# A change to a kernel

A Trainium2 kernel in raw Bass. Each change is traced through the code before it is run; then its result is given, and at the end why.

## The inputs

From the reference program:

~~~python
D_MODEL = 1024
BATCH = 1
SEQ = 256
DEPTH = 1
LRU_WIDTH = 512
LRU_BLOCKS = 8
LRU_BD = LRU_WIDTH // LRU_BLOCKS
LRU_C = 8.0
CONV_W = 4
DIFF_HEADS = 4
DIFF_HD = 64
DIFF_QBLK = 128
SWA_HEADS = 8
SWA_KV_HEADS = 2
SWA_GROUP = SWA_HEADS // SWA_KV_HEADS
SWA_HD = 64
WINDOW = 128
SWA_BLK = WINDOW
N_BRANCHES = 3
BRANCH_WIDTH = 512
REL_BUCKETS = 32
REL_MAX_DIST = 128
N_ATTN_HEADS = DIFF_HEADS + SWA_HEADS
N_EXPERTS = 32
TOP_K = 4
D_FF = 1024
SWIGLU_LIMIT = 7.0
SWIGLU_ALPHA = 1.702
MOE_BLK = 128
NORM_EPS = 1e-6
NEG_INF = -1e30
IN_SPLITS = (LRU_WIDTH, LRU_WIDTH,
             DIFF_HEADS * 2 * DIFF_HD, DIFF_HEADS * 2 * DIFF_HD, DIFF_HEADS * 2 * DIFF_HD,
             SWA_HEADS * SWA_HD, SWA_KV_HEADS * SWA_HD, SWA_KV_HEADS * SWA_HD,
             N_BRANCHES * D_MODEL)
IN_WIDTH = sum(IN_SPLITS)
MEM_LEN = 256
SSM_WIDTH = 512
SSM_GROUP = 16
SSM_GROUPS = SSM_WIDTH // SSM_GROUP
SSM_STATE = 64
DSA_HEADS = 8
DSA_HEAD_DIM = 64
IDX_HEADS = 4
IDX_DIM = 64
def setup_inputs(seed=0):
    out = dict(first_inputs(seed))
    for name, value in second_inputs(seed + 1).items():
        if name != "x":
            out[name + "_2"] = value
    return out
def setup_inputs(seed=0):
    import zlib
    import numpy as np
    out = dict(_drawn_inputs(seed))
    spreads = {}
    factors = {'norm_mix': 3.009,
     'lru_ba': 8.0,
     'lru_bx': 8.0,
     'diff_qnorm': 3.5,
     'diff_knorm': 8.0,
     'diff_subln': 3.221,
     'swa_qnorm': 6.079,
     'swa_knorm': 4.982,
     'swa_sinks': 5.72,
     'b1': 4.225,
     'b2': 5.015,
     'g_mem_2': 8.0,
     'lam_re_2': 200.0,
     'c_re_2': 175.616,
     'g_q_2': 30.292,
     'g_k_2': 28.281,
     'g_qm_2': 8.0,
     'g_km_2': 8.0,
     'b_expert_2': 34.092,
     'lam_im_2': 64.0,
     'log_dt_2': 64.0,
     'b_re_2': 64.0,
     'b_im_2': 64.0,
     'c_im_2': 64.0,
     'w_glu_2': 4.536,
     'g_ffn_2': 6.79,
     'b_group_2': 8.0}
    for name, (base, spread) in spreads.items():
        noise = np.random.default_rng([zlib.crc32(name.encode()), seed]).standard_normal(out[name].shape)
        drawn = base * np.exp(spread * noise) if base else spread * noise
        out[name] = jnp.asarray(drawn.astype(out[name].dtype))
    for name, factor in factors.items():
        out[name] = (out[name] * factor).astype(out[name].dtype)
    return out
~~~

## The kernel

This version passes the check below. Parts that the changes do not touch are left out, as marked.

~~~python
import math
from contextlib import ExitStack
import numpy as np
import concourse.bass as bass
from concourse import mybir
ALU = mybir.AluOpType
ACT = mybir.ActivationFunctionType
F32 = mybir.dt.float32
I32 = mybir.dt.int32
AX = mybir.AxisListType.X
NSLOT = 9
RING = 7
SLOT = 4096
NEG = -1.0e30
LOW = -3.0e38
NE = 32
# ... lines 17 to 43 left out
class Queue:
    def __init__(self, e, sem):
        self.e, self.sem, self.n, self.met = e, sem, 0, {}
    def wait_ge(self, sem, value):
        if self.met.get(id(sem), 0) < value:
            self.e.wait_ge(sem, value)
            self.met[id(sem)] = value
    @property
    def own(self):
        self.wait_ge(self.sem, self.n)
        return self.e
    def __call__(self, ins):
        ins.then_inc(self.sem, 1)
        self.n += 1
        return self.n
    def mark(self):
        return (self.sem, self.n)
def bc(ap, axis, shape):
    return ap.unsqueeze(axis).to_broadcast(shape)
def kpn(w):
    return w.rearrange("(k p) n -> p k n", p=128)
def cut(v, shape):
    if len(shape) == 2:
        return v.rearrange("p (a b) -> p a b", a=shape[0])
    if len(shape) == 3:
        return v.rearrange("p (a b c) -> p a b c", a=shape[0], b=shape[1])
# ... lines 70 to 73 left out
def build(nc, a, out, ctx):
    sem = lambda name: ctx.enter_context(nc.semaphore(name))
    s_pe, s_act, s_dve, s_pool = (sem(n) for n in ("s_pe", "s_act", "s_dve", "s_pool"))
    s_w = [sem(f"s_w{i}") for i in range(NSLOT)]
    s_x, s_c, s_c2, s_cv, s_vr, s_b, s_gb, s_g, s_wa = (
        sem(n) for n in ("s_x", "s_c", "s_c2", "s_cv", "s_vr", "s_b", "s_gb", "s_g", "s_wa"))
    s_rt, s_b1, s_b2, s_pos, s_ssm, s_bc, s_r2, s_out = (
# ... lines 81 to 87 stand in the diff
    small = ctx.enter_context(nc.sbuf_tensor("small", [128, 128], F32))
    psum = ctx.enter_context(nc.psum_tensor("ps", [128, 4096], F32))
    banks = [psum[:, 512 * i:512 * i + 512] for i in range(8)]
    gd = nc.dram_tensor("bias_rows", (12, 384), F32).ap()
    pe, act, dve, pool, got, wts, slot, bank = (Marks(0) for _ in range(8))
    read = Marks((s_pe, 0))
    px, py, psp = Marks(0), Marks(0), Marks(0)
    tables = (pe, act, dve, pool, got, wts, slot, bank, read, px, py, psp)
    def A(off, *shape, part=None):
        n = int(np.prod(shape))
        return cut(ar[:, off:off + n] if part is None else ar[part[0]:part[1], off:off + n], shape)
    def RG_(i, off, *shape):
        n = int(np.prod(shape))
        if i >= RING:
            return A(MORE[i - RING] + off, *shape)
        return cut(ring[:, i * SLOT + off:i * SLOT + off + n], shape)
    def ps(*name):
        return banks[bank[name if len(name) > 1 else name[0]]]
# ... lines 106 to 111 left out
    XV, XNV, YV = A(X, 2, 1024), A(XN, 2, 1024), A(Y, 2, 1024)
# ... lines 113 to 120 left out
    def cols(*shape):
        o = col_at[0]
        col_at[0] += int(np.prod(shape))
        assert col_at[0] <= COL + 512
        return A(o, *shape)
    b_router, sinks, nsink, mod = cols(32), cols(8), cols(8), cols(2, 16)
    A1, A2, cc, sp, spt, halfb = cols(8), cols(8), cols(8), cols(4), cols(4), cols(8)
# ... lines 128 to 135 left out
    rows, row_at = {}, [0]
# ... lines 137 to 148 left out
    for name, _, n in vecs:
        rows[name] = row_at[0]
        row_at[0] += n
    NROW = row_at[0]
    vcol = lambda name, i=0, n=1: VC[:, rows[name] + i:rows[name] + i + n]
# ... lines 154 to 165 left out
    DQ, DK, DV, SQ = (RG_(4, 1024 * i, 2, 512) for i in range(4))
    DQK = RG_(4, 0, 32, 64)
    SQT, SK2, KT2, OTK = RG_(4, 0, 4, 256), RG_(4, 1024, 2, 256), RG_(4, 1536, 2, 256), RG_(4, 3072, 2, 512)
    XR, XC, IG, AA = (RG_(5, 1024 * i, 4, 256) for i in range(4))
    KM, KMJ = RG_(5, 2048, 2, 512), RG_(5, 3072, 2, 512)
    R, GRT = RG_(6, 0, 12, 256), RG_(6, 3072, 4, 256)
# ... lines 172 to 178 left out
    HGB = [A(1024 * i, 8, 128) for i in range(2)]
    ATB = [A(2048 + 1024 * i, 8, 128) for i in range(2)]
# ... lines 181 to 185 left out
    AT2, AC2, YG2 = A(2048, 4, 128), A(3072, 512), A(3584, 1024)
    SB2 = [A(4608 + 256 * i, 2, 128) for i in range(2)]
    SWB2 = A(5120, 1, 2, 128)
    SWT2 = [A(5376 + 256 * i, 1, 256) for i in range(2)]
# ... lines 190 to 205 left out
    TAB = ring[:, 4 * SLOT:6 * SLOT].rearrange("p (j f n) -> p j f n", j=16, f=2)
    LB = [RG_(3, 512 * i, 4, 128) for i in range(2)]
    LC = [RG_(3, 1024 + 512 * i, 4, 128) for i in range(2)]
    BD = [RG_(3, 2048 + 512 * i, 16, 2, 16) for i in range(2)]
    CR, CI = RG_(3, 3072, 4, 128), RG_(3, 3584, 4, 128)
    U, RT, QM = RG_(6, 0, 4, 256), RG_(6, 1024, 2, 896), RG_(6, 2816, 2, 512)
    S5S = ((ring, 3 * SLOT + 2048, 6 * SLOT + 1024), (ar, XN, Y))
    W5 = [[cut(m[:, o:o + 1024], (4, 256)) for o in (o0, o0 + 1024, o1, o1 + 1024)] for m, o0, o1 in S5S]
    YG, SGT = W5[0][2], W5[0][3]
    TC = RG_(6, 3072, 4, 256)
# ... lines 216 to 219 left out
    MSK, RL, VAL, SCO = A(GMo + 960, 2, 256), A(5120, 4, 256), A(GMo + 1472, 256), A(GMo + 1728, 256)
# ... lines 221 to 230 left out
    HALF = lambda h: slice(512 * h, 512 * h + 512)
    TB = lambda tb: slice(128 * tb, 128 * tb + 128)
    def fetcher(q, sems, done, tag=()):
        held, turn, count = [None] * NSLOT, {}, [0] * NSLOT
        def fetch(name, src, *shape, lane):
            k = turn.get(lane, 0)
            turn[lane] = k + 1
            i = lane[k % len(lane)]
            if held[i] is not None:
                q.wait_ge(done, pe[("free",) + held[i]])
                if held[i][0] in ("w1", "w2"):
                    q.wait_ge(s_px, px[("free",) + held[i]])
                    q.wait_ge(s_py, py[("free",) + held[i]])
            q.e.dma_start(RG_(i, 0, *shape), src).then_inc(sems[i], 16)
# ... lines 245 to 253 stand in the diff
        def gate(c):
            fetch(("gate", 1, c), w_in[:, :, 3328 + 512 * c:3840 + 512 * c], 8, 512, lane=d1)
        def branch(n):
            for h in range(2):
                fetch(("br", n, h), kpn(a["w_branch"][0, n])[:, :, HALF(h)], 4, 512, lane=d1)
        fetch(("mem",), a["mem_2"][0].rearrange("(b p) d -> p b d", p=128), 2, 1024, lane=d1)
        for h in range(2):
            fetch(("kv", h), wkv[:, :, HALF(h)], 8, 512, lane=d1)
# ... lines 262 to 264 left out
        for name, c0, n in (("xr", 0, 512), ("gr", 512, 512), ("dq", 1024, 512), ("dk", 1536, 512),
                            ("dv", 2048, 512), ("sq", 2560, 512), ("skv", 3072, 256)):
            fetch((name,), w_in[:, :, c0:c0 + n], 8, n, lane=d1)
# ... lines 268 to 277 left out
        for h in range(2):
            fetch(("wo", 1, h), kpn(a["w_out"][0])[:, :, HALF(h)], 8, 512, lane=d1)
# ... lines 280 to 284 left out
        for u in range(NE):
            w1, w2 = a["w1"][0, u], a["w2"][0, u]
            for c in range(4):
                fetch(("w1", u, c), w1[256 * c:256 * c + 256, :].rearrange("(p r) n -> p r n", r=2), 2, 2048,
                      lane=m1)
            for g in range(2):
                fetch(("w2", u, g), w2[512 * g:512 * g + 512, :].rearrange("(s p r) n -> p s r n", s=2, r=2),
# ... lines 292 to 294 left out
        for name, c0, n in (("kqi", 1024, 452), ("q2", 512, 512), ("qm", 1476, 512)):
            fetch((name,), w_in2[:, :, c0:c0 + n], 8, n, lane=d2)
# ... lines 297 to 302 left out
        q.e.dma_start(BR, a["b_re_2"][0].rearrange("(j q) p h -> (q p) j h", q=2)).then_inc(s_bb, 16)
        q.e.dma_start(BI, a["b_im_2"][0].rearrange("(j q) p h -> (q p) j h", q=2)).then_inc(s_bb, 16)
        fetch(("u",), w_in2[:, :, 0:512], 8, 512, lane=d2)
        q.wait_ge(s_pool, pool["bd"])
        k = 0
        for C, nm in ((CR, "c_re_2"), (CI, "c_im_2")):
            for j in range(4):
                for hf in range(2):
                    p0 = 32 * j + 16 * hf
                    src = a[nm][0].rearrange("(c g) h p -> g h c p", c=4)[2 * j + hf]
                    q.e.dma_start(C[p0:p0 + 16, :, 64 * hf:64 * hf + 64], src).then_inc(s_bc, 16)
                    k += 16
        got["bc"] = k
        def up(n, h, lane):
            w = (a["w_up_ssm_2"], a["w_up_dsa_2"], a["w_up_mem_2"])[n][0]
            fetch(("up", n, h), kpn(w)[:, :, HALF(h)], 4, 512, lane=lane)
        def out2(h, lane):
            fetch(("wo", 2, h), kpn(a["w_out_2"][0])[:, :, HALF(h)], 8, 512, lane=lane)
        for c in range(6):
            fetch(("gate", 2, c), w_in2[:, :, 1988 + 512 * c:2500 + 512 * c], 8, 512, lane=d2)
        up(2, 0, (1,))
        q.wait_ge(s_pe, pe["pv", 2, 11])
        up(2, 1, (7,))
        up(1, 0, (2,))
        up(1, 1, (0,))
        fetch(("glu",), kpn(a["w_glu_2"][0]), 4, 512, lane=(1,))
        up(0, 0, (7,))
# ... lines 330 to 335 stand in the diff
                out2(0, (0,))
                out2(1, (1,))
                q.wait_ge(s_dve, dve["branch", 2, 0])
# ... lines 339 to 351 stand in the diff
        def claim(self, *name, lane=ALL):
            name = name if len(name) > 1 else name[0]
            k = self.turn.get(lane, 0)
            self.turn[lane] = k + 1
            i = lane[k % len(lane)]
            if i in self.held:
                self.t.wait_ge(*read[self.held[i]])
            self.held[i] = name
            bank[name] = i
            return banks[i]
        def weights(self, *name):
            name = self.tag + name
            self.t.wait_ge(self.sems[slot[name]], wts[name])
            return slot[name]
        def free(self, *name):
            pe[("free",) + self.tag + name] = self.t.n
        def sums(self, o, pairs):
            for i, (l, r) in enumerate(pairs):
                ins = self.t.e.matmul(o, l, r, start=(i == 0), stop=(i == len(pairs) - 1))
            return self.t(ins)
# ... lines 372 to 376 left out
    def tensor(t):
        w = Tensor(t, s_w)
# ... lines 379 to 385 left out
    def tensor_ada(t, w, p, h, lane=ALL):
        W = RG_(w.weights("ada", p, h), 0, 8, 512)
# ... lines 388 to 395 left out
    def tensor_ada_out(t, w, p, h, lane=ALL):
# ... lines 397 to 405 left out
    def tensor_start(t, w):
# ... lines 407 to 411 left out
        MX = RG_(w.weights("mem"), 0, 2, 1024)
# ... lines 413 to 420 left out
        for h in range(2):
            W = RG_(w.weights("kv", h), 0, 8, 512)
            for tb in range(2):
                b = w.claim("kv", h, tb)
                pe["kv", h, tb] = w.sums(b[:, :], [(MEMT[:, k, TB(tb)], W[:, k, :]) for k in range(8)])
# ... lines 426 to 431 left out
        pe["gs"] = w.sums(b[0:12, 0:384], [(REL, OH)])
# ... lines 433 to 437 left out
    def tensor_features(t, w, name, src=None, ks=range(8)):
        for k in ks:
            b = w.claim(name, k)
            for tb in range(2):
                ins = t.e.transpose(b[:, TB(tb)], (XNV if src is None else src)[:, tb, TB(k)], ident)
            pe[name, k] = t(ins)
    def tensor_turned(t, w, name, tb, src):
        t.wait_ge(s_dve, dve["scaled", name, tb])
        for g in range(2):
            b = w.claim(name, tb, g)
            for i in range(4):
                ins = t.e.transpose(b[:, TB(i)], src[:, tb, TB(4 * g + i)], ident)
            pe[name, tb, g] = t(ins)
    def proj_f(t, w, name):
        W = RG_(w.weights(name), 0, 8, 512)
        for f in range(4):
            b = w.claim(name, f)
            pe[name, f] = w.sums(b[:, 0:256], [(W[:, k, TB(f)], HV[:, k, :]) for k in range(8)])
        w.free(name)
    def proj_r(t, w, name, n, after=None):
        W = RG_(w.weights(name), 0, 8, n)
        for tb in range(2):
# ... lines 460 to 462 left out
            pe[name, tb] = w.sums(b[:, 0:n], [(HV[:, k, TB(tb)], W[:, k, :]) for k in range(8)])
        w.free(name)
    def gate_half(t, w, blk, i):
        c, tb, half = i // 4, i // 2 % 2, i % 2
        if half == 0:
            w.claim("gate", blk, c, tb, lane=FILL)
        W = RG_(w.weights("gate", blk, c), 0, 8, 512)
# ... lines 470 to 476 left out
    def turned(t, w, name, src, n):
        for c in range(n):
            b = w.claim(name, c, lane=REST)
            for tb in range(2):
                ins = t.e.transpose(b[:, TB(tb)], src[:, tb, TB(c)], ident)
# ... lines 482 to 488 left out
    def tensor_dense1(t, w):
# ... lines 490 to 506 left out
        for c in range(4):
            t.wait_ge(s_dve, dve["xc", c])
            for i, W in enumerate((WA, WX)):
                b = w.claim("lru", c, i)
                pe["lru", c, i] = w.sums(b[:, 0:256], [(W[:, c, :], XC[:, c, :])])
# ... lines 512 to 590 left out
        W = [RG_(w.weights("wo", blk, h), 0, 8, 512) for h in range(2)]
        for tb in range(2):
# ... lines 593 to 601 left out
    TL1, TL2, HL, YL = (4, 5, 6), (3, 4, 5), (0, 1, 2), (6, 7)
# ... lines 603 to 605 left out
        n, met = t.n, dict(t.met)
# ... lines 607 to 609 left out
        t.met = met
    def either(t, x, count, limit, body):
        n, m, met = t.n, x.n, dict(t.met)
# ... lines 613 to 615 left out
        t.met = met
        with t.e.Else():
            if m > 0:
                t.e.wait_ge(x.sem, m)
            t.e.nop().then_inc(x.sem, x.n - m)
# ... lines 621 to 644 left out
    def gather(t, w, m, u, lane):
# ... lines 646 to 651 left out
        t.wait_ge(s_act, act["rows", m])
# ... lines 653 to 657 left out
    def spread(t, w, m, u, lane):
        t.wait_ge(s_act, act["yg", m, u, 0])
        W, G = ((SWT, YG_[0]), (SWT2, YG2))[m - 1]
        for tb in range(2):
            for h in range(2):
                b = w.claim("sp", m, u, 0, tb, h, lane=lane)
                pe["sp", m, u, 0, tb, h] = w.sums(b[:, :], [(W[u % 2][:, 0, TB(tb)], G[:, HALF(h)])])
    def tensor_moe1(t, w):
# ... lines 666 to 670 left out
        for tb in range(2):
# ... lines 672 to 676 left out
        for tb in range(2):
# ... lines 678 to 685 left out
        def spread1(u, count):
            spread(t, w, 1, u, TL1)
            def second_half():
                t.wait_ge(s_act, act["yg", 1, u, 1])
# ... lines 690 to 698 left out
        for u in range(NE):
            HG, AT_ = HGB[u % 2], ATB[u % 2]
# ... lines 701 to 736 left out
            count = counts[u]
# ... lines 738 to 793 left out
        spread1(NE - 1, counts[NE - 1])
    def tensor_dense2(t, w):
        e = t.e
        for tb in range(2):
# ... lines 798 to 804 left out
        def index(tb):
            for pr in range(2):
                for i in range(2):
                    r = slice(64 * i, 64 * i + 64)
                    b = w.claim("ix", tb, pr, i, lane=REST)
                    pe["ix", tb, pr, i] = w.sums(b[:, 0:256], [(QIT[r, pr, TB(tb)], KIT[r, :])])
# ... lines 811 to 814 left out
        index(0)
# ... lines 816 to 819 left out
        index(1)
# ... lines 821 to 837 left out
        def driven(c):
            for jj in range(4):
                r = slice(32 * jj, 32 * jj + 32)
                b = w.claim("bu", c, jj, lane=(2, 3, 4, 5))
                w.sums(b[:, 0:256], [(LB[0][r, c, :], U[r, c, :])])
                pe["bu", c, jj] = w.sums(b[:, 256:512], [(LB[1][r, c, :], U[r, c, :])])
# ... lines 844 to 896 left out
        def up(n, h, lane):
            src = (OSS, OD2, OM)[n]
            W = RG_(w.weights("up", n, h), 0, 4, 512)
            for tb in range(2):
                b = w.claim("up", n, h, tb, lane=lane)
                pe["up", n, h, tb] = w.sums(b[:, :], [(src[:, k, TB(tb)], W[:, k, :]) for k in range(4)])
# ... lines 903 to 923 left out
        t.wait_ge(s_act, act["yg"])
        W = RG_(w.weights("glu"), 0, 4, 512)
        for f in range(4):
            b = w.claim("glu", f)
            pe["glu", f] = w.sums(b[:, 0:256], [(W[:, k, TB(f)], YG[:, k, :]) for k in range(4)])
# ... lines 929 to 933 left out
    def tensor_moe2(t, w):
        e = t.e
        tensor_route(t, w, 2, W36, 36, 32)
        gather(t, w, 2, 0, TL2)
        for u in range(NE // 4):
            HG, AT_ = HGB[u % 2], AT2
            rows = [slice(32 * i, 32 * i + 32) for i in range(4)]
            t.wait_ge(s_act, act["hg", 2, u])
            for nm in ("w_gate_2", "w_up_2"):
                W = [RG_(w.weights(nm, u, i), 0, 8, 512) for i in range(4)]
                b = w.claim(nm, u, lane=HL)
                pe[nm, u] = t(w.quarters(b, [[(HG[:, r, rows[i]], W[i][:, r, :]) for i in range(4)]
                                             for r in range(8)]))
                for i in range(4):
                    w.free(nm, u, i)
            if u > 0:
                spread(t, w, 2, u - 1, TL2)
            if u + 1 < NE // 4:
                gather(t, w, 2, u + 1, TL2)
            t.wait_ge(s_dve, dve["ac2", u])
            b = w.claim("at2", u, lane=TL2)
            for r in range(4):
                ins = e.transpose(b[:, TB(r)], AC2[:, TB(r)], ident)
# ... lines 957 to 969 stand in the diff
    class Region:
        def __init__(self, q, m, sem_):
            self.q = Queue(q.e, sem_)
            self.q.met = dict(q.met)
# ... lines 974 to 981 left out
        def __exit__(self, *exc):
            if exc[0] is None:
                p_pe, p_act, p_dve, _ = past_sems[self.m - 1]
                for s, table in ((p_pe, pe), (p_act, act), (p_dve, dve)):
                    self.q.wait_ge(s, table["past", self.m])
            return self.cond.__exit__(*exc)
    def sync_past1(q):
# ... lines 989 to 995 stand in the diff
                for h in range(2):
                    fetch(("w2", x, h), kpn(a["w2"][0, x])[:, :, HALF(h)], 8, 512, lane=ALL[:7])
# ... lines 998 to 1004 stand in the diff
                for h in range(2):
                    fetch(("down", x, h), kpn(a["w_down_2"][0, x])[:, :, HALF(h)], 4, 512, lane=ALL[:7])
    def down(t, w, m, x, nk, name):
        for h in range(2):
            W = RG_(w.weights(name, x, h), 0, nk, 512)
            for tb in range(2):
                b = w.claim("pd", m, x, h, tb)
                pe["pd", m, x, h, tb] = w.sums(b[:, :], [(AT[x % 2][:, k, TB(tb)], W[:, k, :]) for k in range(nk)])
            w.free(name, x, h)
    def tensor_past1(t):
        pe["end", 1] = t.n
        p_pe, p_act, p_dve, p_w = past_sems[0]
        with Region(t, 1, p_pe) as r:
            w = Tensor(r, p_w, ("past1",))
# ... lines 1019 to 1021 left out
            r.wait_ge(s_pb, 16)
            for x in range(NE):
                for s in range(4):
                    W = RG_(w.weights("w1", x, s), 0, 8, 512)
                    for f in range(2):
                        b = w.claim("p1", x, 2 * s + f)
                        for par in range(2):
                            c0 = 256 * f + par
                            pe["p1", x, 2 * s + f, par] = w.sums(
# ... lines 1031 to 1038 left out
    def tensor_past2(t):
        pe["end", 2] = t.n
        p_pe, p_act, p_dve, p_w = past_sems[1]
        with Region(t, 2, p_pe) as r:
            w = Tensor(r, p_w, ("past2",))
            for x in range(NE):
                for f in range(4):
                    W = [RG_(w.weights(nm, x), 0, 8, 512) for nm in ("w_gate_2", "w_up_2")]
                    b = w.claim("p2", x, f)
                    for i in range(2):
                        pe["p2", x, f, i] = w.sums(b[:, 256 * i:256 * i + 256],
                                                   [(W[i][:, k, TB(f)], HV[:, k, :]) for k in range(8)])
                for nm in ("w_gate_2", "w_up_2"):
                    w.free(nm, x)
                r.wait_ge(p_dve, dve["pa", 2, x])
                down(r, w, 2, x, 4, "down")
            pe["past", 2] = r.n
    def vector_down(v, m, x):
        p_pe = past_sems[m - 1][0]
# ... lines 1058 to 1064 stand in the diff
    def vector_past1(q):
        dve["end", 1] = q.n
        p_pe, p_act, p_dve, p_w = past_sems[0]
        with Region(q, 1, p_dve) as v:
            for c in range(4):
# ... lines 1070 to 1073 left out
            for k in range(8):
                v.wait_ge(p_pe, pe["ph", k])
# ... lines 1076 to 1078 left out
            for x in range(NE):
                for f in range(8):
                    glu, lin, sg = TMP[f % 2]
                    b = ps("p1", x, f)
                    v.wait_ge(p_pe, pe["p1", x, f, 1])
# ... lines 1084 to 1088 left out
                    if x > 1:
                        v.wait_ge(p_pe, pe["pd", 1, x - 2, 1, 1])
# ... lines 1091 to 1094 left out
    def vector_past2(q):
        dve["end", 2] = q.n
        p_pe, p_act, p_dve, p_w = past_sems[1]
        with Region(q, 2, p_dve) as v:
            for x in range(NE):
                for f in range(4):
# ... lines 1101 to 1104 left out
                    if x > 1:
                        v.wait_ge(p_pe, pe["pd", 2, x - 2, 1, 1])
# ... lines 1107 to 1112 left out
    def scalar_past1(q):
        act["end", 1] = q.n
        p_pe, p_act, p_dve, p_w = past_sems[0]
        with Region(q, 1, p_act) as s:
            for x in range(NE):
# ... lines 1118 to 1121 left out
    def scalar_past2(q):
        act["end", 2] = q.n
        p_pe, p_act, p_dve, p_w = past_sems[1]
        with Region(q, 2, p_act) as s:
            for x in range(NE):
                for f in range(4):
                    s.wait_ge(p_pe, pe["p2", x, f, 1])
# ... lines 1129 to 1133 left out
    def vector(v):
        vector_start(v)
        vector_dense1(v)
        vector_moe1(v)
        vector_past1(v)
# ... lines 1139 to 1146 stand in the diff
    def scaled_rows(v, dst, src, r):
        for tb in range(2):
            n = v(v.own.tensor_scalar(dst[:, tb, :], src[:, tb, :], r[:, tb:tb + 1], None, ALU.mult))
        return n
    def scaled_block(v, name, tb, dst, src):
# ... lines 1152 to 1155 left out
        dve["scaled", name, tb] = v(v.own.tensor_scalar(dst[:, tb, :], src[:, tb, :], r, None, ALU.mult))
# ... lines 1157 to 1180 left out
    def turned_v(v, name, dst, n, gain, after=None):
# ... lines 1182 to 1190 left out
    def vector_ada_out(v, p, h):
        v.wait_ge(s_pe, pe["mod", p, h])
        b = ps("mod", p, h)
        if p in (2, 5):
            v.wait_ge(s_gb, 32)
            g = (GM if p == 2 else GF)[:, HALF(h)]
# ... lines 1197 to 1202 left out
    def vector_scale(v, A_, nm, p):
        v(v.own.scalar_tensor_tensor(out=A_, in0=mod[:, p, 8:16], scalar=1.0, in1=vcol(nm, 0, 8),
                                     op0=ALU.add, op1=ALU.mult))
    def vector_start(v):
# ... lines 1207 to 1210 left out
        v(v.own.scalar_tensor_tensor(out=cc, in0=cc, scalar=1.0, in1=craw, op0=ALU.add, op1=ALU.mult))
        v(v.own.tensor_scalar(cc, cc, 0.5, None, ALU.mult))
        dve["cb"] = v(v.own.tensor_copy(CB, bc(cc, 2, [128, 8, 32])))
        MX = RG_(slot["mem",], 0, 2, 1024)
# ... lines 1215 to 1222 left out
        dve["xn"] = scaled_rows(v, XNV, XV, rx)
# ... lines 1224 to 1248 left out
    def vector_constants(v):
# ... lines 1250 to 1252 left out
        v(v.own.tensor_scalar(sp, vcol("lam", 0, 4), -1.0, 0.0, ALU.mult, ALU.max))
        v(v.own.tensor_tensor(sp, sp, spt, ALU.add))
        v(v.own.tensor_scalar(sp, sp, -4.0, None, ALU.mult))
# ... lines 1256 to 1277 left out
    def vector_dense1(v):
# ... lines 1279 to 1292 left out
        v(v.own.scalar_tensor_tensor(out=XR, in0=XR, scalar=1.0, in1=bc(sp, 2, [128, 4, 256]),
                                     op0=ALU.add, op1=ALU.mult))
        dve["rg"] = v.n
        v(v.own.scalar_tensor_tensor(out=XC, in0=IG, scalar=1.0, in1=XC, op0=ALU.add, op1=ALU.mult))
# ... lines 1297 to 1368 left out
        o3, j3 = (z.rearrange("p b (h w) -> p (b h) w", w=128) for z in (OTK, RG_(5, 2048, 2, 512)))
# ... lines 1370 to 1382 left out
        for tb in range(2):
            for h in range(2):
                v.wait_ge(s_pe, pe["wo", 1, tb, h])
                o = XV[:, tb, HALF(h)]
                v(v.own.tensor_tensor(OTMP[h], ps("wo", 1, tb, h)[:, :], GM[:, HALF(h)], ALU.mult))
# ... lines 1388 to 1391 left out
            scaled_block(v, "h2", tb, XS, XV)
    def vector_merge(v, blk, name, order, between):
        first = order[0]
        for n in order:
            for h in range(2):
                v.wait_ge(s_act, act["gate", blk, 5])
                for tb in range(2):
                    G = GATE[2 * n + h][:, tb, :]
                    o = MG[:, tb, HALF(h)]
# ... lines 1401 to 1419 left out
        v(v.own.scalar_tensor_tensor(out=RK, in0=rk, scalar=1.0, in1=SEL[m - 1], op0=ALU.add, op1=ALU.mult))
# ... lines 1421 to 1428 left out
    def vector_select(v, m, u):
# ... lines 1430 to 1443 left out
            four = [z[:, :, 4 * u:4 * u + 4].unsqueeze(3).to_broadcast([128, 2, 4, 32]) for z in (RK, CMB)]
            S = SB2[u % 2].rearrange("p b (x s) -> p b x s", x=4)
            v(v.own.tensor_tensor(S, iota[:, 0:32].unsqueeze(1).unsqueeze(1).to_broadcast([128, 2, 4, 32]), four[0],
                                  ALU.is_equal))
            k = v(v.own.tensor_tensor(SWB2[:, 0].rearrange("p b (x s) -> p b x s", x=4), S, four[1], ALU.mult))
# ... lines 1449 to 1461 stand in the diff
                    v.wait_ge(s_ps, psp[u, tb, h])
                    add(1, tb, h)
        if m == 1:
            n, met = v.n, dict(v.met)
            count = v.e.value_load(flag(u))
            with v.e.If(count > 64):
# ... lines 1468 to 1472 left out
    def vector_moe1(v):
# ... lines 1474 to 1481 left out
        for tb in range(2):
            v(v.own.max(TOP[:, tb, :], E[:, tb, :]))
        dve["nm", 1] = v(v.own.tensor_scalar(NM, TOP[:, :, 0], -1.0, None, ALU.mult))
        v(v.own.memset(TOP[:, :, 4:8], LOW))
        for tb in range(2):
# ... lines 1487 to 1500 left out
        for tb in range(2):
            for h in range(2):
                v.wait_ge(s_pe, pe["y0", tb, h])
                v(v.own.tensor_copy(YV[:, tb, HALF(h)], ps("y0", tb, h)[:, :]))
                read["y0", tb, h] = v.mark()
        vector_ada_out(v, 5, 1)
        v.wait_ge(s_act, act["rows", 1])
# ... lines 1508 to 1510 left out
        for u in range(NE):
            if u + 1 < NE:
                vector_select(v, 1, u + 1)
            for n in range(4):
                M = TM[n % 2]
# ... lines 1516 to 1535 left out
        vector_spread(v, 1, NE - 1)
# ... lines 1537 to 1543 left out
    def vector_dense2(v):
        for tb in range(2):
            v(v.own.tensor_tensor(YV[:, tb, :], YV[:, tb, :], GF, ALU.mult))
            dve["x2", tb] = v(v.own.tensor_tensor(XV[:, tb, :], XV[:, tb, :], YV[:, tb, :], ALU.add))
        for tb in range(2):
            scaled_block(v, "h3", tb, XNV, XV)
        for tb in range(2):
# ... lines 1551 to 1567 left out
        own = KD
        v(v.own.tensor_tensor(own, PR.rearrange("p (b q) -> p b q", b=2), bc(ident, 1, [128, 2, 128]), ALU.mult))
        v(v.own.tensor_reduce(POS, own, AX, ALU.add))
        for tb in range(2):
# ... lines 1572 to 1593 left out
        v.wait_ge(s_bb, 32)
# ... lines 1595 to 1635 left out
        def index(tb):
            M = MSK[:, tb, :]
            v(v.own.tensor_scalar(VAL, PR, POS[:, tb:tb + 1], None, ALU.is_le))
            for h in range(4):
                v.wait_ge(s_act, act["relu", tb, h // 2, h % 2])
                w = WI[:, tb, h:h + 1]
                if h == 0:
                    v(v.own.tensor_scalar(M, RL[:, h, :], w, None, ALU.mult))
                else:
                    v(v.own.scalar_tensor_tensor(out=M, in0=RL[:, h, :], scalar=w, in1=M, op0=ALU.mult, op1=ALU.add))
            dve["rl", tb] = v.n
            v(v.own.tensor_tensor(M, M, VAL, ALU.mult))
            v(v.own.tensor_scalar(SCO, VAL, -1.0, -NEG, ALU.add, ALU.mult))
            v(v.own.tensor_tensor(M, M, SCO, ALU.add))
            for k in range(8):
                src = M if k == 0 else SCO
                v(v.own.max(M8, src))
                v(v.own.match_replace(SCO, M8, src, LOW))
            v(v.own.tensor_tensor(M, SCO, M, ALU.not_equal))
            v(v.own.tensor_tensor(M, M, VAL, ALU.mult))
            dve["msk", tb] = v(v.own.tensor_scalar(M, M, -1.0, -NEG, ALU.add, ALU.mult))
        index(0)
# ... lines 1658 to 1665 left out
        index(1)
# ... lines 1667 to 1766 left out
        for h in range(2):
            gated(0, h)
            v(v.own.tensor_tensor(MG[:, :, HALF(h)], GATE[h], GATE[2 + h], ALU.add))
        dve["mg", 2] = v.n
        for tb in range(2):
            for h in range(2):
                v.wait_ge(s_pe, pe["wo", 2, tb, h])
                o = XV[:, tb, HALF(h)]
# ... lines 1775 to 1778 left out
            scaled_block(v, "h4", tb, XS, XV)
    def vector_moe2(v):
# ... lines 1781 to 1789 left out
        for tb in range(2):
            v(v.own.max(T8[:, tb, :], E16[:, tb, :]))
        dve["nm", 2] = v(v.own.tensor_scalar(NM, T8[:, :, 0], -1.0, None, ALU.mult))
        v(v.own.memset(T8[:, :, 1:8], LOW))
        for tb in range(2):
# ... lines 1795 to 1801 left out
        for tb in range(2):
            v(v.own.max(T8[:, tb, :], E40[:, tb, :]))
        v.wait_ge(s_act, act["gg"])
        dve["nm", 3] = v(v.own.tensor_scalar(NM, T8[:, :, 0], -1.0, None, ALU.mult))
        v(v.own.reciprocal(GG, GS2))
        v(v.own.memset(T8[:, :, 2:8], LOW))
        for tb in range(2):
            v(v.own.match_replace(R40[:, tb, :], T8[:, tb, :], E40[:, tb, :], LOW))
        v(v.own.tensor_tensor(R40, R40, E40, ALU.not_equal))
        v.wait_ge(s_act, act["ex"])
        v(v.own.tensor_tensor(EX, EX, R40[:, :, 0:32], ALU.mult))
        v(v.own.tensor_reduce(GS2, EX, AX, ALU.add))
        v(v.own.reciprocal(GS2, GS2))
        v(v.own.tensor_tensor(GS2, GS2, GG, ALU.mult))
# ... lines 1816 to 1822 stand in the diff
            v(v.own.tensor_tensor(sg, ps("w_gate_2", u)[:, :], sg, ALU.mult))
            read["w_gate_2", u] = v.mark()
            if u + 1 < NE // 4:
                vector_select(v, 2, u + 1)
            v.wait_ge(s_pe, pe["w_up_2", u])
# ... lines 1828 to 1835 left out
        vector_spread(v, 2, NE // 4 - 1)
# ... lines 1837 to 1847 left out
    def root_block(s, name, tb, ready, junk):
        s.wait_ge(s_dve, ready)
        act["sq", name, tb] = s(s.own.activation(junk[:, tb, :], XV[:, tb, :], ACT.Square,
                                                 accum_out=ssx[:, tb:tb + 1]))
        root(s, ssx[:, tb:tb + 1], (name, tb))
    def squares(s, name, src, junk, ss):
        for tb in range(2):
            n = s(s.own.activation(junk[:, tb, :], src[:, tb, :], ACT.Square, accum_out=ss[:, tb:tb + 1]))
        act["sq", name] = n
    def scalar_start(s):
# ... lines 1858 to 1861 left out
        e.dma_start(XV, a["x"][0].rearrange("(b p) d -> p b d", p=128)).then_inc(s_x, 16)
        s.wait_ge(s_dve, dve["cg"])
        act["c"] = s(s.own.activation(cc, craw, ACT.Tanh, scale=0.5))
        MX = RG_(slot["mem",], 0, 2, 1024)
        s.wait_ge(s_w[slot["mem",]], wts["mem",])
        squares(s, "mem", MX, YV, ssm_)
        root(s, ssm_, "mem")
        k = 0
        for name, src, n in vecs:
            width = 64 if name in ("dqn", "dkn", "sqn", "skn") else 128
            for o in range(0, 128, width):
                e.dma_start(VR[rows[name]:rows[name] + n, o:o + width], src).then_inc(s_vr, 16)
# ... lines 1874 to 1876 left out
        squares(s, "x", XV, XNV, ssx)
# ... lines 1878 to 1882 left out
        for dst, src in few:
            e.dma_start(dst, src).then_inc(s_b, 16)
# ... lines 1885 to 1887 left out
        for W, nm in ((WA, "lru_wa"), (WX, "lru_wx")):
            for hf in range(2):
                r = slice(64 * hf, 64 * hf + 64)
                e.dma_start(W[r, :, r], a[nm][0].rearrange("(c h) i j -> h i c j", h=2)[hf]).then_inc(s_wa, 16)
# ... lines 1892 to 1903 left out
        s(s.own.activation(spt, spt, ACT.Exp, scale=-1.0))
# ... lines 1905 to 1916 left out
        for tb in range(2):
# ... lines 1918 to 1922 left out
        c, tb = g // 2, g % 2
# ... lines 1924 to 1952 left out
    def scalar_dense1(s):
# ... lines 1954 to 1973 left out
        for tb in range(2):
# ... lines 1975 to 1999 left out
        for tb in range(2):
            root_block(s, "h2", tb, dve["x1", tb, 1], YV)
        k = 0
        for dst, src in ((PRI.bitcast(I32), a["positions_2"][0:1, :].partition_broadcast(128)),
                         (GQ, a["g_q_2"][0:1, :].partition_broadcast(128)),
                         (GK, a["g_k_2"][0:1, :].partition_broadcast(128)), (INV, a["consts"][:, 1408:1440])):
            s.e.dma_start(dst, src).then_inc(s_pos, 16)
            k += 16
        got["pos"] = k
    def scalar_again(s, m):
        for k in range(0, 8, 2):
            b = ps("rows", m, k)
            s.wait_ge(s_pe, pe["rows", m, k])
# ... lines 2013 to 2020 left out
    def scalar_gather(s, m, u, l1, between=None):
        s.wait_ge(s_pe, pe["swt", m, u])
        n = 3 - m
        if u > 1:
            s.wait_ge(s_pe, pe["sp", m, u - 2, 0, 1, 1])
# ... lines 2026 to 2042 left out
    def scalar_moe1(s):
        s.wait_ge(s_dve, dve["nm", 1])
        for tb in range(2):
# ... lines 2046 to 2051 left out
        def sigmoid(u, n):
            M = TM[n % 2]
            s.wait_ge(s_dve, dve["glu", u, n])
            act["sg", u, n] = s(s.own.activation(M[:, 512:768], M[:, 0:256], ACT.Sigmoid, scale=1.702))
        def evict(u, n):
# ... lines 2057 to 2063 left out
            for h in range(2):
                k = s(s.own.activation(YG_[n // 2][64 * (n % 2):64 * (n % 2) + 64, HALF(h)],
# ... lines 2066 to 2068 left out
        for u in range(NE):
            sigmoid(u, 0)
            turned_act(s, u, 0, (0,))
            if u + 1 < NE:
# ... lines 2073 to 2078 left out
            if u > 0:
                s.wait_ge(s_pe, pe["sp", 1, u - 1, 0, 1, 1])
# ... lines 2081 to 2083 left out
            for n in (1, 2, 3):
                k = evict(u, n)
                if n % 2:
                    act["yg", 1, u, n // 2] = k
# ... lines 2088 to 2102 left out
    def scalar_dense2(s):
        e = s.e
        for tb in range(2):
# ... lines 2106 to 2118 left out
        for tb in range(2):
# ... lines 2120 to 2169 left out
        act["yg"] = s(s.own.activation(YG, TC, ACT.Gelu_apprx_tanh))
# ... lines 2171 to 2182 left out
        for tb in range(2):
            root_block(s, "h4", tb, dve["x3", tb, 1], YV)
    def scalar_moe2(s):
        s.wait_ge(s_dve, dve["nm", 2])
        for tb in range(2):
# ... lines 2188 to 2190 left out
        s.wait_ge(s_dve, dve["nm", 3])
        for tb in range(2):
# ... lines 2193 to 2197 left out
        for u in range(NE // 4):
# ... lines 2199 to 2202 left out
            if u + 1 < NE // 4:
                scalar_gather(s, 2, u + 1, l1)
            s.wait_ge(s_pe, pe["at2", u])
            if u > 0:
                s.wait_ge(s_pe, pe["l2_2", u - 1, 1])
            act["at2", u] = s(s.own.activation(AT2,
                                               ps("at2", u)[:, :].rearrange("p (f s) -> p f s", f=4), ACT.Copy))
            read["at2", u] = s.mark()
            if u > 0:
                s.wait_ge(s_pe, pe["sp", 2, u - 1, 0, 1, 1])
            for h in range(2):
# ... lines 2214 to 2220 stand in the diff
        pool["bd"] = g(g.own.memset(RG_(3, 2048, 2048), 0.0))
        g.wait_ge(s_act, act["sin"])
        g(g.own.memset(TAB[:, :, 0, 0:1], 1.0))
        g(g.own.memset(TAB[:, :, 1, 0:1], 0.0))
        g(g.own.tensor_copy(TAB[:, :, 0, 1:2], CO.unsqueeze(2)))
        g(g.own.tensor_copy(TAB[:, :, 1, 1:2], SI.unsqueeze(2)))
        n = 2
        while n < 256:
# ... lines 2229 to 2236 left out
            for j in range(0, 16, step):
                js = slice(j, j + step)
                shape = [128, step, 2, n]
                c, s = (K4[i][:, js].unsqueeze(3).to_broadcast(shape) for i in (0, 2))
# ... lines 2241 to 2254 left out
    def _(e):
        sync(Queue(e, None))
    @block.tensor
    def _(e):
        tensor(Queue(e, s_pe))
    @block.vector
    def _(e):
        vector(Queue(e, s_dve))
    @block.scalar
    def _(e):
        scalar(Queue(e, s_act))
    @block.gpsimd
    def _(e):
# ... lines 2268 to 2287 left out
_INS = ["x", "c", "w_ada", "b_ada", "norm_mix", "norm_ffn", "w_in", "conv_w", "conv_b", "lru_wa", "lru_ba", "lru_wx",
# ... lines 2289 to 2293 left out
        "w_gate_2", "w_up_2", "w_down_2"]
def kernel(**inputs):
# ... lines 2296 to 2301 left out
    for name in _INS + ["consts"]:
        v = np.ascontiguousarray(inputs[name])
        arrays[f"in_{name}"] = v
        args[name] = nc.dram_tensor(f"in_{name}", v.shape, mybir.dt.from_np(v.dtype), kind="ExternalInput").ap()
# ... lines 2306 to 2309 left out
~~~

## The check

Each version is built for the chip and then run in the instruction-level simulator with its race detector on. The run must end, and the outputs must be finite and agree with the reference within bounds. A version can fail by a data race, a semaphore race, a deadlock, NaN or inf, wrong values, a read of memory that it has not written, or a refusal by the build. The simulator fills memory that was never written with NaN and refuses most reads of bytes that still belong to an earlier tile. The race detector takes semaphore waits and drains, with what follows from them, as order. Queue order serves between TensorE's matmuls and transposes, except in the row-tile case below; on another engine it does not order a compute instruction's write after an earlier compute instruction's read, whatever the distance. It also counts as data races, when nothing orders them, two engines on one PSUM bank and 32-partition quadrant, reads included; two matmuls from different row tiles of one tiling mode into one bank and quadrant; and two Pool instructions in which different Q7 cores both read or both write the same 16 partitions, the cores being counted from each operand's start partition. A wait on an engine's compute instruction covers its earlier compute instructions. Most reads of SBUF or PSUM bytes last written under another tensor's name are refused, padding included.

## Change 1, to the kernel above

~~~diff
--- before.py
+++ after.py
@@ -81,7 +81,7 @@
         sem(n) for n in ("s_rt", "s_b1", "s_b2", "s_pos", "s_ssm", "s_bc", "s_r2", "s_out"))
     past_sems = [[sem(f"p{n}{i}") for n in ("pe", "act", "dve")] + [[sem(f"pw{i}_{j}") for j in range(NSLOT)]]
                  for i in range(2)]
-    s_pb, s_bb = sem("s_pb"), sem("s_bb")
+    s_pb, s_bb, s_rest = sem("s_pb"), sem("s_bb"), sem("s_rest")
     s_px, s_py, s_ps = sem("s_px"), sem("s_py"), sem("s_ps")
     ring = ctx.enter_context(nc.sbuf_tensor("ring", [128, RING * SLOT], F32))
     ar = ctx.enter_context(nc.sbuf_tensor("ar", [128, 24400], F32))
@@ -245,9 +245,11 @@
             count[i] += 16
             held[i] = tag + name
             slot[tag + name], wts[tag + name] = i, count[i]
-        return fetch
+        def rest(name, src, *shape):
+            q.e.dma_start(RG_(held.index(tag + name), SLOT // 2, *shape), src).then_inc(s_rest, 16)
+        return fetch, rest
     def sync(q):
-        fetch = fetcher(q, s_w, s_pe)
+        fetch, rest = fetcher(q, s_w, s_pe)
         d1 = (0, 1, 2, 3)
         def ada(p, h):
             fetch(("ada", p, h), w_ada[:, :, 1024 * p + 512 * h:1024 * p + 512 * h + 512], 8, 512, lane=d1)
@@ -330,6 +332,7 @@
         up(0, 1, (2,))
         units = [(nm, u, i) for u in range(NE // 4) for nm in ("w_gate_2", "w_up_2", "w_down_2") for i in range(4)]
         lanes = (3, 4, 5, 6, 8, 7, 2, 0, 1)
+        last = []
         q.wait_ge(s_pe, pe["sy", 3])
         for k, (nm, u, i) in enumerate(units):
             if k == 3:
@@ -339,13 +342,19 @@
             if k == 4:
                 q.wait_ge(s_pe, pe["up", 0, 1, 1])
             r = 4 if nm == "w_down_2" else 8
-            fetch((nm, u, i), a[nm][0, 4 * u + i].rearrange("(p r) n -> p r n", r=r), r, SLOT // r,
-                  lane=(lanes[k % 9],))
+            src = a[nm][0, 4 * u + i].rearrange("(p r) n -> p r n", r=r)
+            if k < len(units) - 4:
+                fetch((nm, u, i), src, r, SLOT // r, lane=(lanes[k % 9],))
+            else:
+                fetch((nm, u, i), src[:, 0:2, :], 2, 1024, lane=(lanes[k % 9],))
+                last.append(((nm, u, i), src[:, 2:4, :]))
+        for name, src in last:
+            rest(name, src, 2, 1024)
         sync_past2(q)
-        for tb in range(2):
-            q.wait_ge(s_dve, dve["out", tb])
-            q.e.dma_start(out[0, 128 * tb:128 * tb + 128, :], XV[:, tb, :]).then_inc(s_out, 16)
-        q.wait_ge(s_out, 32)
+        for h, tb in ((0, 0), (0, 1), (1, 0), (1, 1)):
+            q.wait_ge(s_dve, dve["sum", 2, NE // 4 - 1, 0, tb, h])
+            q.e.dma_start(out[0, 128 * tb:128 * tb + 128, HALF(h)], XV[:, tb, HALF(h)]).then_inc(s_out, 16)
+        q.wait_ge(s_out, 64)
     class Tensor:
         def __init__(self, t, sems, tag=()):
             self.t, self.sems, self.tag, self.held, self.turn = t, sems, tag, {}, {}
@@ -957,13 +966,33 @@
             pe["at2", u] = t(ins)
             W = [RG_(w.weights("w_down_2", u, i), 0, 4, 1024) for i in range(4)]
             t.wait_ge(s_act, act["at2", u])
+            if u == NE // 4 - 1:
+                tensor_last(t, w, W, AT_, rows)
+                break
             for h in range(2):
                 b = w.claim("l2_2", u, h, lane=YL)
                 pe["l2_2", u, h] = t(w.quarters(b, [[(AT_[:, r, rows[i]], W[i][:, r, HALF(h)]) for i in range(4)]
                                                     for r in range(4)]))
             for i in range(4):
                 w.free("w_down_2", u, i)
-        spread(t, w, 2, NE // 4 - 1, TL2)
+    def tensor_last(t, w, W, AT_, rows):
+        u = NE // 4 - 1
+        bs = [w.claim("l2_2", u, h, lane=YL) for h in range(2)]
+        for g in range(2):
+            if g == 1:
+                t.wait_ge(s_rest, 64)
+            for h in range(2):
+                for r in (2 * g, 2 * g + 1):
+                    for i in range(4):
+                        ins = t.e.matmul(bs[h][32 * i:32 * i + 32, :], AT_[:, r, rows[i]], W[i][:, r, HALF(h)],
+                                         start=(r == 0), stop=(r == 3))
+                if g == 1:
+                    pe["l2_2", u, h] = t(ins)
+        for h in range(2):
+            t.wait_ge(s_act, act["yg", 2, u, h])
+            for tb in range(2):
+                b = w.claim("sp", 2, u, 0, tb, h, lane=TL2)
+                pe["sp", 2, u, 0, tb, h] = w.sums(b[:, :], [(SWT2[u % 2][:, 0, TB(tb)], YG2[:, HALF(h)])])
     def settle(q, m):
         for s, table in ((s_pe, pe), (s_act, act), (s_dve, dve)):
             q.wait_ge(s, table["end", m])
@@ -989,7 +1018,7 @@
         p_pe, p_act, p_dve, p_w = past_sems[0]
         with Region(q, 1, None) as r:
             r.e.dma_start(B1P, a["b1"][0]).then_inc(s_pb, 16)
-            fetch = fetcher(r, p_w, p_pe, ("past1",))
+            fetch, _ = fetcher(r, p_w, p_pe, ("past1",))
             for x in range(NE):
                 for s in range(4):
                     fetch(("w1", x, s), kpn(a["w1"][0, x])[:, :, HALF(s)], 8, 512, lane=ALL[:7])
@@ -998,7 +1027,7 @@
     def sync_past2(q):
         p_pe, p_act, p_dve, p_w = past_sems[1]
         with Region(q, 2, None) as r:
-            fetch = fetcher(r, p_w, p_pe, ("past2",))
+            fetch, _ = fetcher(r, p_w, p_pe, ("past2",))
             for x in range(NE):
                 for nm in ("w_gate_2", "w_up_2"):
                     fetch((nm, x), kpn(a[nm][0, x]), 8, 512, lane=ALL[:7])
@@ -1058,7 +1087,7 @@
         for h in range(2):
             for tb in range(2):
                 v.wait_ge(p_pe, pe["pd", m, x, h, tb])
-                o = YV[:, tb, HALF(h)]
+                o = (YV, XV)[m - 1][:, tb, HALF(h)]
                 v(v.own.scalar_tensor_tensor(out=o, in0=ps("pd", m, x, h, tb)[:, :], scalar=CO_[:, tb, x:x + 1],
                                              in1=o, op0=ALU.mult, op1=ALU.add))
                 read["pd", m, x, h, tb] = v.mark()
@@ -1139,8 +1168,6 @@
         vector_dense2(v)
         vector_moe2(v)
         vector_past2(v)
-        for tb in range(2):
-            dve["out", tb] = v(v.own.tensor_tensor(XV[:, tb, :], XV[:, tb, :], YV[:, tb, :], ALU.add))
     def mean_root(v, ss, width, name):
         dve["ms", name] = v(v.own.tensor_scalar(ss, ss, 1.0 / width, 1e-6, ALU.mult, ALU.add))
         v.wait_ge(s_act, act["root", name])
@@ -1449,13 +1476,15 @@
         dve["sel", m, u] = k
     def vector_spread(v, m, u):
         def add(i, tb, h):
-            o = YV[:, tb, HALF(h)]
-            v(v.own.tensor_tensor(o, ps("sp", m, u, i, tb, h)[:, :], o, ALU.add))
+            o = (YV, XV)[m - 1][:, tb, HALF(h)]
+            dve["sum", m, u, i, tb, h] = v(v.own.tensor_tensor(o, ps("sp", m, u, i, tb, h)[:, :], o, ALU.add))
             read["sp", m, u, i, tb, h] = v.mark()
-        for tb in range(2):
-            for h in range(2):
-                v.wait_ge(s_pe, pe["sp", m, u, 0, tb, h])
-                add(0, tb, h)
+        order = [(tb, h) for tb in range(2) for h in range(2)]
+        if m == 2 and u == NE // 4 - 1:
+            order = [(tb, h) for h in range(2) for tb in range(2)]
+        for tb, h in order:
+            v.wait_ge(s_pe, pe["sp", m, u, 0, tb, h])
+            add(0, tb, h)
         def second_half():
             for tb in range(2):
                 for h in range(2):
@@ -1816,7 +1845,6 @@
         dve["cmb", 2] = v(v.own.tensor_tensor(CMB, EX, bc(GS2, 2, [128, 2, 32]), ALU.mult))
         vector_ranks(v, 2, 32)
         vector_select(v, 2, 0)
-        v(v.own.memset(YV, 0.0))
         for u in range(NE // 4):
             sg = SG2
             v.wait_ge(s_act, act["sg2", u])
@@ -2214,7 +2242,10 @@
                 s.wait_ge(s_pe, pe["l2_2", u, h])
                 n = s(s.own.activation(YG2[:, HALF(h)], ps("l2_2", u, h)[:, :], ACT.Copy))
                 read["l2_2", u, h] = s.mark()
-            act["yg", 2, u, 0] = n
+                if u == NE // 4 - 1:
+                    act["yg", 2, u, h] = n
+            if u < NE // 4 - 1:
+                act["yg", 2, u, 0] = n
     def gpsimd(g):
         pool["wax"] = g(g.own.memset(A(WAXo, 1024), 0.0))
         g.wait_ge(s_dve, dve["x2", 1])
~~~

### Trace

Step 1. Hunks in order.
- `s_rest`: one new semaphore.
- `fetcher` also returns `rest`, a DMA into `RG_(held.index(...), SLOT // 2, ...)` that increments `s_rest` by 16.
- `sync` unpacks the pair and adds `last = []`.
- Unit loop: the last four units fetch only rows 0:2 (2048 columns). Rows 2:4 go through `rest`.
- Output: four half-width DMAs after `sync_past2`, waiting on `dve["sum", 2, 7, 0, tb, h]`; `s_out` reaches 64.
- `tensor_moe2`: u = 7 goes to `tensor_last`, which splits the down product by r and orders the spread h outer.
- Both past fetchers unpack the pair.
- `vector_down` and `vector_spread` accumulate into XV for m = 2. The final XV + YV add and `memset(YV)` go.
- `scalar_moe2`: at u = 7 each half has its own `act["yg", 2, 7, h]`.

Step 2. Which slots do the split fetches use? `units` has 8·3·4 = 96 entries, so k = 92..95 are `("w_down_2", 7, 0..3)`. With `lanes[k % 9]`, the indices 2, 3, 4, 5 give slots 5, 6, 8, 7. At k = 0 and k = 50 the condition `k < 92` keeps the whole fetch. At k = 92 the first part fills columns 0..2047 of slot 5 as (2, 1024). `rest` fills 2048..4095 as (2, 1024). The reader views `RG_(slot, 0, 4, 1024)`, so r = 2 starts at column 2048. The halves agree with `src[:, 0:2, :]` and `src[:, 2:4, :]`.

Step 3. Does `held.index` find the right slot? `held[i] = tag + name` is set with tag `()`. The four names are unique and held in four different slots, with no later main fetch before `rest`. Slots 8 and 7 resolve through `MORE` with the offset added, inside the 4096 columns that a whole fetch covered.

Step 4. Could a `rest` DMA overwrite columns still being read? Slot 5 was held by k = 83, `("w_down_2", 6, 3)`. Slot 7 was held by k = 86, `("w_gate_2", 7, 2)`. The fetch of each unit ran `q.wait_ge(done, pe[("free",) + held[i]])` on the same queue before its `rest` was issued, and sequencer waits hold back later issues. Both halves sit behind that wait.

Step 5. Semaphore arithmetic. Each first part adds 16 to its own slot semaphore, and `wts` counts 16. The four `rest` DMAs add 64 to `s_rest`, which nothing else in the printed lines touches. PE waits for 64, the full sum, so the DMA page's warning about partial counts on a shared semaphore is met: no lower value is waited on.

Step 6. Deadlock around that wait? PE stops at g = 1 until sync has issued four rests. Sync needs the frees of k = 83..86: the first is set at u = 6, the others after the `w_gate_2` matmuls of u = 7. Both precede `tensor_last` in PE's program. No cycle.

Step 7. Accumulation in `tensor_last`. `bs` takes both YL banks, 6 and 7. `claim` waits for act's reads of `("l2_2", 6, h)`, which depend only on earlier PE work. The order is g0: h0 r0,r1; h1 r0,r1; g1: h0 r2,r3; h1 r2,r3. `start=(r == 0)` occurs once per bank and quadrant. The Trainium skill states that `first_mm` clears bits only in the written bank and quadrants, so opening bank 7 leaves bank 6's partial sums accumulating. Each r is used once and stop falls at r = 3. Operands have K = 128 and M = 32: four column tiles, one row tile, so no row-tile conflict. Output `bs[h][32 * i:32 * i + 32, :]` is 512 fp32, one bank.

Step 8. Act reads the h = 0 bank after `pe["l2_2", 7, 0]`, the last matmul of that bank. PE then writes only the other bank. `t(ins)` attaches the increment to the i = 3 matmul, and matmuls complete in order. No bank collision.

Step 9. YG2 halves. Act's copy of half 0 of u = 7 follows `pe["sp", 2, 6, 0, 1, 1]`, the last spread of u = 6, which keeps tb outer, so (1,1) is last there. PE reads half 0 after `act["yg", 2, 7, 0]` while act may write half 1: disjoint columns. `SWT2[1]` was written by `scalar_gather(s, 2, 7, ...)` during u = 6, earlier on act, so the yg wait covers it. `n` is still defined for u < 7, where `act["yg", 2, u, 0]` remains the mark of h = 1.

Step 10. Spread banks 3, 4, 5. Claim order is (tb,h) = (0,0), (1,0), (0,1), (1,1). The fourth claim waits for the first's `read`. Vector's `order` at u = 7 is the same sequence, so that read comes without needing the fourth product. Had vector kept tb outer it would wait for (0,1) second, but the changed list matches. At u = 3 both sides use tb outer.

Step 11. The removed `memset(YV)`. Who reads YV afterwards? The m = 2 adds now pick `(YV, XV)[m - 1]` = XV, and the final add is gone. For m = 1 the index 0 keeps YV in `add` and in `vector_down`. The remaining YV use is act's Square junk for "h4", written and not read in the printed lines. `v.own` on the following instruction renews the same-engine wait, so none is lost.

Step 12. Is XV free to be changed in moe2? It held x3 until the old last add, so no overlay lives there. Its readers are `root_block(s, "h4", ...)` on act and `scaled_block(v, "h4", tb, XS, XV)` on vector. The scaled value needs the root that follows that Square; the wait inside `scaled_block` is in left-out lines. Even apart from it, vector's first add waits for `pe["sp", 2, 0, ...]`, and PE reaches that only after `act["yg", 2, 0, 0]`, later on act than the Square. That closes it. `tensor_past2` reads HV, not XV.

Step 13. Output against the overflow region. Vector's region adds into XV under `p_dve`. Sync passes `sync_past2` first, whose `__exit__` waits for `p_dve` at `table["past", 2]` inside the taken branch, so the DMAs read final rows. If the branch is not taken, `dve["sum", 2, 7, 0, tb, h]` orders each half; own-waits make it cover the earlier adds on those columns. If the region's entry settles outside the branch, `met` merely skips a satisfied wait.

Step 14. Past fetches into slots 5 and 6 against `rest`: PE's end count lies beyond its `s_rest` wait, and `settle` waits for `s_pe` at `end`. The call of `settle` is in left-out lines. The `free` marks skipped at u = 7 have no reader, since the past fetcher starts with empty `held`.

Step 15. Out coverage: four [128, 512] blocks, 4·16 = 64, matching `q.wait_ge(s_out, 64)`. Values: x3 + sum in another order, only fp32 rounding.

Step 16. No fault was found. The riskiest new access is the in-place XV accumulation with direct half-width output, closed by the region exit wait on `p_dve` and the `sum` marks. Next comes the split weight load, closed by `t.wait_ge(s_rest, 64)`. The forecast is a pass, with residual doubt in the region's unseen entry.

Verdict before the run: it passes the check (chance of passing: 89 in 100).

### Result

The version passed the check. It also gave the right result on a Trainium2 chip.

## Why change 1 passed

A near version failed with a semaphore race:

~~~text
SemaphoreRace: PE (I-20975) waits for semaphore $109 s_w5 >= 624, which can be met by SP (I-1106) (incremented it to 624) and also by SP (I-1111) (incremented it to 640): on hardware the wait may pass after either.
~~~

From that version to this one:

~~~diff
--- before.py
+++ after.py
@@ -82,5 +82,5 @@
     past_sems = [[sem(f"p{n}{i}") for n in ("pe", "act", "dve")] + [[sem(f"pw{i}_{j}") for j in range(NSLOT)]]
                  for i in range(2)]
-    s_pb, s_bb = sem("s_pb"), sem("s_bb")
+    s_pb, s_bb, s_rest = sem("s_pb"), sem("s_bb"), sem("s_rest")
     s_px, s_py, s_ps = sem("s_px"), sem("s_py"), sem("s_ps")
     ring = ctx.enter_context(nc.sbuf_tensor("ring", [128, RING * SLOT], F32))
@@ -247,8 +247,5 @@
             slot[tag + name], wts[tag + name] = i, count[i]
         def rest(name, src, *shape):
-            i = held.index(tag + name)
-            q.e.dma_start(RG_(i, SLOT // 2, *shape), src).then_inc(sems[i], 16)
-            count[i] += 16
-            slot[tag + name + ("rest",)], wts[tag + name + ("rest",)] = i, count[i]
+            q.e.dma_start(RG_(held.index(tag + name), SLOT // 2, *shape), src).then_inc(s_rest, 16)
         return fetch, rest
     def sync(q):
@@ -984,6 +981,5 @@
         for g in range(2):
             if g == 1:
-                for i in range(4):
-                    w.weights("w_down_2", u, i, "rest")
+                t.wait_ge(s_rest, 64)
             for h in range(2):
                 for r in (2 * g, 2 * g + 1):
~~~

The easiest place to break was the split load of the last four `w_down_2` units. Each first half is fetched with `then_inc(sems[i], 16)`, and PE waits for that slot's count through `w.weights("w_down_2", u, i)`. Its second half is issued with no wait for the first to land.

The near version put the second half on the same `sems[i]`. For slot 5, which takes k = 92, PE's wait for `s_w5 >= 624` could be met by I-1106, which raised it to 624, and by I-1111, which raised it to 640. The first is likely the leading half and the second the `rest` DMA.

The Trainium skill's DMA page gives the rule: engines finish independently, so two DMAs in flight on one semaphore can fill each other's count, and a wait for less than their full total can pass early; it advises one semaphore per in-flight slot. The message states the checker's form of it.

This version sends the second halves to `then_inc(s_rest, 16)`. Each slot semaphore then stops at the value PE waits for. The four DMAs on `s_rest` add up to 64, and the only printed wait is `t.wait_ge(s_rest, 64)`, the full total, so no partial fill can meet it. That wait stands before the g = 1 matmuls, the first to read r = 2 and r = 3.

The trace in hindsight. The forecast was right. Step 5 decided it: 16 on each slot semaphore, 4·16 = 64 on `s_rest`, no lower wait. It did not say what sharing the slot semaphore would have done. Steps 2 to 4 recount correctly: k = 92..95 give slots 5, 6, 8, 7, and k = 83 and 86 are the earlier holders of slots 5 and 7.

Step 11 is false in "The remaining YV use is act's Square junk for "h4"": that Square ends `scalar_dense2`, before the removed memset's place, and other printed YV uses exist, all earlier; no printed line reads YV after that place.

Steps 9 (the writer of `SWT2`), 13 and 14 (region entry and `settle`) rested on left-out lines; the pass settles those doubts for the check.

To carry over. When one load is split into two DMAs and a consumer waits for the first part alone, check that the second part, if ordered neither after that wait nor after the first part's increment, does not increment the semaphore of that wait, and that the second part's wait asks for the full total of the DMAs that may be in flight on its semaphore.
